# A change to a kernel

A Trainium2 kernel in raw Bass. Each change is traced through the code before it is run; then its result is given, and at the end why.

## The inputs

From the reference program:

~~~python
D_MODEL = 1024
BATCH = 1
SEQ = 512
DEPTH = 2
CTX_LEN = 256
GRID_W = 64
HEAD_DIM = 64
N_HEADS_A = (D_MODEL // 2) // HEAD_DIM
N_KV_A = N_HEADS_A // 4
GQA_GROUP = N_HEADS_A // N_KV_A
WINDOW = 128
BLOCK = 128
BAND = BLOCK + 2 * WINDOW
CONV_CH = D_MODEL // 4
CONV_W = 3
DIFF_DIM = 32
N_HEADS_C = (D_MODEL // 4) // (2 * DIFF_DIM)
N_EXPERTS = 16
EXPERT_FF = D_MODEL
CAPACITY_FACTOR = 2
ROPE_THETA = 10000.0
EPS = 1e-6
NEG_INF = -1e30
A_Q = N_HEADS_A * HEAD_DIM
A_KV = N_KV_A * HEAD_DIM
C_QK = N_HEADS_C * 2 * DIFF_DIM
C_V = N_HEADS_C * 2 * DIFF_DIM
PROJ_SPLITS = (A_Q, A_KV, A_KV, CONV_CH, CONV_CH, CONV_CH, C_QK, C_QK, C_V)
PROJ_DIM = A_Q + 2 * A_KV + 3 * CONV_CH + 2 * C_QK + C_V
MIX_DIM = A_Q + CONV_CH + C_V
kernel_name = 'hybrid_parallel_heads_ec_moe_dit'
_drawn_inputs = setup_inputs
def setup_inputs(seed: int = 0) -> dict:
    key = jax.random.key(seed)
    ks = jax.random.split(key, 20)
    D = D_MODEL
    f32 = jnp.float32
    def nrm(k, shape, s):
        return jax.random.normal(k, shape, f32) * s
    return {
        'x': nrm(ks[0], (BATCH, SEQ, D), 1.0),
        'c': nrm(ks[1], (BATCH, D), 1.0),
        'ctx': nrm(ks[2], (BATCH, CTX_LEN, D), 1.0),
        'c_ctx': nrm(ks[3], (D,), 1.0),
        'w_ada': nrm(ks[4], (DEPTH, D, 6 * D), 0.5 * D ** -0.5),
        'b_ada': nrm(ks[5], (DEPTH, 6 * D), 0.02),
        'norm1': 1.0 + nrm(ks[6], (DEPTH, D), 0.02),
        'norm2': 1.0 + nrm(ks[7], (DEPTH, D), 0.02),
        'w_in': nrm(ks[8], (DEPTH, D, PROJ_DIM), D ** -0.5),
        'w_out': nrm(ks[9], (DEPTH, MIX_DIM, D), MIX_DIM ** -0.5),
        'attn_sink': nrm(ks[10], (DEPTH, N_HEADS_A), 0.5),
        'conv_w': nrm(ks[11], (DEPTH, CONV_W, CONV_CH), CONV_W ** -0.5),
        'diff_lambda': nrm(ks[12], (DEPTH, 4, DIFF_DIM), 0.1),
        'diff_subln': 1.0 + nrm(ks[13], (DEPTH, 2 * DIFF_DIM), 0.02),
        'router': nrm(ks[14], (DEPTH, D, N_EXPERTS), D ** -0.5),
        'w_gate': nrm(ks[15], (DEPTH, N_EXPERTS, D, EXPERT_FF), D ** -0.5),
        'w_up': nrm(ks[16], (DEPTH, N_EXPERTS, D, EXPERT_FF), D ** -0.5),
        'w_down': nrm(ks[17], (DEPTH, N_EXPERTS, EXPERT_FF, D), EXPERT_FF ** -0.5),
        'norm_final': 1.0 + nrm(ks[18], (D,), 0.02),
    }
def setup_inputs(seed=0):
    import zlib
    import numpy as np
    out = dict(_drawn_inputs(seed))
    spreads = {}
    factors = {'norm1': 5.367,
     'norm2': 6.235,
     'attn_sink': 8.0,
     'diff_subln': 190.915,
     'norm_final': 23.819,
     'diff_lambda': 2.739}
    for name, (base, spread) in spreads.items():
        noise = np.random.default_rng([zlib.crc32(name.encode()), seed]).standard_normal(out[name].shape)
        drawn = base * np.exp(spread * noise) if base else spread * noise
        out[name] = __import__('jax').numpy.asarray(drawn.astype(out[name].dtype))
    for name, factor in factors.items():
        out[name] = (out[name] * factor).astype(out[name].dtype)
    return out
~~~

## The kernel

This version passes the check below. Parts that the changes do not touch are left out, as marked.

~~~python
import math
from contextlib import ExitStack
import numpy as np
import concourse.bass as bass
from concourse import mybir
F32 = mybir.dt.float32
F32R = mybir.dt.float32r
BF16 = mybir.dt.bfloat16
U32 = mybir.dt.uint32
ALU = mybir.AluOpType
ACT = mybir.ActivationFunctionType
AX_X = mybir.AxisListType.X
P = 128
# ... lines 14 to 17 left out
RING = 12
SLOT = 2048
HEAD = 64
DIFF = 32
CAPACITY_FACTOR = 2
CONV_W = 3
SMALL_LOADS = 10
def rope_tables(seq):
    pos = np.arange(seq)
    parts = []
# ... lines 28 to 31 left out
        for axis in ((pos // GRID_W).astype(np.float32), (pos % GRID_W).astype(np.float32)):
# ... lines 33 to 39 left out
def build_program(nc, x, c, ctx, c_ctx, w_ada, b_ada, norm1, norm2, w_in, w_out, attn_sink, conv_w,
                  diff_lambda, diff_subln, router, w_gate, w_up, w_down, norm_final, rope, out):
    DEPTH, D, PROJ = w_in.shape
    SEQ, CTX = x.shape[1], ctx.shape[1]
    NX, NC = SEQ // P, CTX // P
    NB = NX + NC
    T = NB * P
    KD = D // P
    NE = router.shape[2]
    F = w_gate.shape[3]
    KF = F // P
    CAPX, CAPC = CAPACITY_FACTOR * SEQ // NE, CAPACITY_FACTOR * CTX // NE
    CAP = CAPX + CAPC
# ... lines 53 to 59 left out
    UNITS_E = 12
    es = ExitStack()
    def sb(name, shape, dt=F32):
        return es.enter_context(nc.sbuf_tensor(name, shape, dt))
    def sem(name):
        return es.enter_context(nc.semaphore(name))
    res = nc.dram_tensor("residual", (T, D), F32, kind="Internal").ap()
    xnd = nc.dram_tensor("normed_rows", (T, D), F32, kind="Internal").ap()
    ring = sb("ring", [P, RING, SLOT])
    arena_at = nc.sbuf_base
    arena = sb("arena", [P, 25348])
    BIG = 7680
    def area(off, *dims):
        n = int(np.prod(dims))
        ap = arena[:, off:off + n]
        if len(dims) == 2:
            ap = ap.rearrange("p (a b) -> p a b", a=dims[0])
        return ap
# ... lines 78 to 94 left out
    upad = area(WK, 2, PADX + PADC)
    ytmp = area(WK + 1544, PADX + PADC - 2)
    n_x = [area(BIG + 8448 + D * n, D) for n in range(3)]
    n_n = [area(BIG + 8448 + 3072 + D * n, D) for n in range(2)]
    n_j = area(BIG + 8448 + 5120, D)
    o_x = [area(BIG + D * n, D) for n in range(3)]
    o_n = [area(BIG + 3072 + D * n, D) for n in range(2)]
    o_h = [area(BIG + 5120 + D * n, 8, P) for n in range(2)]
# ... lines 103 to 109 stand in the diff
    work = area(BIG + 16128, SEQ)
# ... lines 111 to 125 stand in the diff
    halves = sb("halves", [P, P])
    sel = sb("sel", [48, NE])
    eps = sb("eps", [P, 1])
    packr = arena[0:62, 0:P]
    packb = arena[0:96, P:2 * P]
    pack = sb("pack", [P, 62])
    bcol = sb("bcol", [P, DEPTH, 48])
    cs = sb("cs", [P, KD, 2])
    modrow = sb("modrow", [2, 512])
    mod = sb("mod", [P, DEPTH, 48, 2])
    acol = sb("acol", [P, DEPTH, 2, KD, 2])
# ... lines 137 to 139 left out
    lam2 = sb("lam2", [P, DEPTH, 2])
    nlam = sb("nlam", [P, DEPTH])
    sublc = sb("sublc", [P, DEPTH])
    stat = sb("stat", [P, 3, NB])
    smx = sb("smx", [P, 3, 8])
    rout = sb("rout", [P, DEPTH, KD, NE])
    aff = sb("aff", [P, NB, NE])
    affm = sb("affm", [P, 2, NB])
# ... lines 148 to 160 stand in the diff
        return psum[:, b * 512 + off:b * 512 + off + n]
    units = []
    where = {}
    def plan(key, srcs):
        where[key] = len(units)
# ... lines 166 to 186 left out
    free = sem("ring_free")
    landed = [sem(f"ring_landed{s}") for s in range(RING)]
    def slot(n, k):
        return ring[:, n % RING, :].rearrange("p (k m) -> p k m", k=k)
    def arrive(e, n):
        e.wait_ge(landed[n % RING], 16 * (n // RING + 1))
# ... lines 193 to 221 left out
    def plink(e, ins):
        chains["p"] += 1
        ins.then_inc(pch, 1)
        e.wait_ge(pch, chains["p"])
# ... lines 226 to 252 left out
    ATT = [attention(l) for l in range(DEPTH)]
    def signals(l):
        nu, ni, n = len(ATT[l][1]), len(ATT[l][0]), nq(l)
        s = dict.fromkeys("xn rt nt hd ha kvc ta ke vdc tb kde".split(), NB)
        s |= dict.fromkeys("pa pb".split(), NB - 1)
        s |= dict.fromkeys("rope ropeb".split(), NX)
        s |= dict.fromkeys("qe qde x1 ort orc oxn ot od oa lg".split(), n)
        s |= dict.fromkeys("S nm exp scaled".split(), nu)
# ... lines 261 to 271 stand in the diff
        return s
    SIGNALS = [signals(l) for l in range(DEPTH)]
    stage_sem = {name: sem(name) for name in SIGNALS[0]}
    class Layer:
        def __init__(self, l):
            self.base = {name: sum(SIGNALS[j][name] for j in range(l)) for name in stage_sem}
        def __getitem__(self, name):
            return stage_sem[name]
        def __call__(self, name, value):
            return stage_sem[name], value + self.base[name]
    LS = [Layer(l) for l in range(DEPTH)]
# ... lines 283 to 302 left out
    GATE0, UP, GATE, DOWN, DOWN_LAST = 0, 4, 8, 12, 8
    PAIR_LOOPS = (NE - 2) // 2
    def unit_no(l, e, m):
        return e * UNITS_E + (where[("exp", l)] + m)
# ... lines 307 to 311 left out
    def column(t, e):
        return t[:, e:e + 1] if isinstance(e, int) else t[:, bass.ds(e, 1)]
# ... lines 314 to 316 left out
    def _(sp):
        def load(n):
            if n >= RING:
                sp.wait_ge(free, n - RING + 1)
            src, k = units[n]
            sp.dma_start(slot(n, k), src).then_inc(landed[n % RING], 16)
        n = 0
        sp.wait_ge(s_cload, 16 * SMALL_LOADS)
        for l in range(DEPTH):
            base = where[("exp", l)]
            while n < base:
                if l and n == where[("win", l)] + 3:
                    for j in range(3):
                        sp.wait_ge(*LS[l](f"nx{j}", 16))
# ... lines 331 to 333 left out
            def load_matrix(which, expert, e, m0):
                for q in range(4):
                    m = base + m0 + q
                    sp.wait_ge(free, unit_no(l, e, m0 + q) + (1 - RING))
                    src = wv[which][expert, q] if isinstance(expert, int) else wv[which][bass.ds(expert, 1), q]
                    sp.dma_start(slot(m, 2), src).then_inc(landed[m % RING], 16)
# ... lines 340 to 344 left out
            load_matrix(1, NE - 1, NE - 1, UP)
            load_matrix(2, NE - 1, NE - 1, DOWN_LAST)
            n = base + UNITS_E * NE
    @block.gpsimd
    def _(pool):
        pool.memset(ident[:], 0.0)
        pool.memset(identb[:], 0.0)
        pool.memset(masks[:], 0.0)
# ... lines 353 to 358 stand in the diff
        for t in (ident, identb):
            pool.affine_select(out=t[:], in_=t[:], compare_op=ALU.not_equal, fill=1.0, base=0,
                               pattern=[[-1, P]], channel_multiplier=1)
        pool.affine_select(out=masks[:, 0, :], in_=masks[:, 0, :], compare_op=ALU.is_ge, fill=MASKED, base=0,
                           pattern=[[1, P]], channel_multiplier=-1)
        pool.affine_select(out=masks[:, 1, :], in_=masks[:, 1, :], compare_op=ALU.is_ge, fill=MASKED, base=0,
                           pattern=[[-1, P]], channel_multiplier=1)
        plink(pool, pool.affine_select(out=sel[:], in_=sel[:], compare_op=ALU.not_equal, fill=1.0, base=0,
                                       pattern=[[-1, NE]], channel_multiplier=1))
        pool.affine_select(out=sel[:], in_=sel[:], compare_op=ALU.not_equal, fill=1.0, base=-32,
                           pattern=[[-1, NE]], channel_multiplier=1).then_inc(s_const, 1)
        for l in range(DEPTH):
            L = LS[l]
            def rows(b):
                if l == 0:
                    return x[0, toks(b), :] if b < NX else ctx[0, (b - NX) * P:(b - NX + 1) * P, :]
# ... lines 375 to 380 stand in the diff
                    pool.wait_ge(*L("xn", t - 2))
                pool.dma_start(n_x[t % 3], rows(t)).then_inc(L[f"nx{t % 3}"], 16)
                if t == 2:
# ... lines 384 to 389 left out
            for t in range(nq(l)):
                pool.wait_ge(*L("x1", t + 1))
                pool.dma_start(res[toks(t), :], o_x[t % 3]).then_inc(L[f"stx{t % 3}"], 16)
# ... lines 393 to 398 left out
                pool.wait_ge(*L(f"stx{j}", 16 * len(range(j, nq(l), 3))))
            for j in range(2):
                pool.wait_ge(*L(f"stn{j}", 16 * len(range(j, nq(l), 2))))
# ... lines 402 to 407 stand in the diff
                                        ).then_inc(L["gat"], 16)
            gather()
            pool.wait_ge(*L("gat", 16))
            pool.wait_ge(*L("xt", 1))
            plink(pool, pool.tensor_copy(gidx[0:n_tok, :], iT[0:n_tok, 1:2]))
            gather()
# ... lines 414 to 441 stand in the diff
        pool.dma_start(g1row[0], norm_final.rearrange("(a n) -> a n", a=1).broadcast_to([P, D])).then_inc(s_nf, 16)
        for t in range(3):
            pool.dma_start(o_x[t], res[toks(t), :]).then_inc(f_in[t % 3], 16)
        for t in range(NX):
            pool.wait_ge(f_out, t + 1)
            pool.dma_start(out[0, toks(t), :], o_x[t % 3]).then_inc(s_end, 16)
            if t + 3 < NX:
                pool.wait_ge(s_end, 16 * (t + 1))
                pool.dma_start(o_x[t % 3], res[toks(t + 3), :]).then_inc(f_in[t % 3], 16)
        pool.wait_ge(s_end, 16 * NX)
    @block.scalar
    def _(act):
# ... lines 454 to 469 left out
        act.activation(cs[:].rearrange("p k s -> p s k"), pack[:, 0:16].rearrange("p (s k) -> p s k", s=2),
                       ACT.Silu).then_inc(s_cs, 1)
# ... lines 472 to 474 left out
        for l in range(DEPTH):
            L = LS[l]
            for i in range(NB + 2):
# ... lines 478 to 489 left out
                if 1 <= i <= NB:
# ... lines 491 to 504 left out
                    act.activation(v_sb[:, t, :], bank(kb, P, P), ACT.Copy).then_inc(L["kvc"], 1)
# ... lines 506 to 529 left out
            for cc in range(2):
# ... lines 531 to 533 left out
                act.activation(upad[:, cc, 1:1 + SEQ], bank(2 + cc), ACT.Copy).then_inc(L["cu"], 1)
            items, us = ATT[l]
            for i in range(len(us) + 2):
                if i < len(us):
# ... lines 538 to 541 left out
                    act.activation(prob[i % 4][:, 0:u.width], bank(2 * (i % 2), u.width), ACT.Exp,
                                   bias=smx[:, 0, i % 8:i % 8 + 1], accum_out=smx[:, 1, i % 8:i % 8 + 1]
                                   ).then_inc(L["exp"], 1)
                if i >= 2 and us[i - 2].item.last == i - 2:
# ... lines 546 to 550 left out
                    act.activation(PT[it.m % 2][:, 0:n, :], bank(4, n * P).rearrange("p (a m) -> p a m", a=n),
                                   ACT.Copy).then_inc(L["c4"], 1)
# ... lines 553 to 562 left out
            for i in range(nq(l) + 1):
# ... lines 564 to 572 left out
                if i >= 1:
# ... lines 574 to 577 left out
                    for k in range(4, 8):
                        ins = act.activation(o_h[t % 2][:, k, :], bank(5, P, (k - 4) * P), ACT.Identity,
                                             bias=mod[:, l, 24 + k, s:s + 1], scale=acol[:, l, 1, k, s:s + 1])
                    ins.then_inc(L["oa"], 1)
                if i < nq(l):
                    t = i
                    act.wait_ge(*L("orc", t + 1))
# ... lines 585 to 620 stand in the diff
            act.activation(stat[:, 1, t:t + 1], stat[:, 0, t:t + 1], ACT.Sqrt, bias=eps[:], scale=1.0 / D
                           ).then_inc(f_rms, 1)
    @block.tensor
    def _(pe):
        mm, tr = pe.matmul, pe.transpose
        pe.wait_ge(s_const, 1)
        pe.wait_ge(s_cload, 16 * SMALL_LOADS)
        tr(bank(0, 62), packr, ident[0:62, 0:62])
        tr(bank(1, 96), packb, ident[0:96, 0:96]).then_inc(s_pack, 1)
        pe.wait_ge(s_cs, 1)
        def ada_mm(gi):
            l, g = ada_order[gi]
            if gi:
                pe.wait_ge(s_col, gi)
            n = where[("ada", l, g)]
            for k in range(KD):
# ... lines 637 to 640 left out
                if k % 4 == 3:
                    ins.then_inc(free, 1)
        def ada_tr(gi):
            pe.wait_ge(s_row, gi + 1)
# ... lines 645 to 647 left out
        for gi in range(4):
            ada_mm(gi)
            ada_tr(gi)
        for l in range(DEPTH):
            L = LS[l]
            last = l == DEPTH - 1
            win = where[("win", l)]
            for i in range(NB + 2):
# ... lines 656 to 664 left out
                if 1 <= i <= NB:
# ... lines 666 to 673 left out
                    for j in range(3):
# ... lines 675 to 681 left out
                        if t == (NX if last and j < 2 else NB) - 1:
                            ins.then_inc(free, 1)
                        elif j == 2:
                            ins.then_inc(L["pa"], 1)
                if i >= 2:
# ... lines 687 to 697 left out
                    tr(bank(7, P), rk[t % 2], ident[:]).then_inc(L["ta"], 1)
            for i in range(NB + 1):
                if i < NB:
# ... lines 701 to 706 left out
                    for j in range(3):
# ... lines 708 to 715 left out
                        if t == (NX if last and j < 1 else NB) - 1:
                            ins.then_inc(free, 1)
# ... lines 718 to 734 left out
            for j in range(6):
# ... lines 736 to 749 left out
                ins.then_inc(free if cc else L["pc"], 1)
# ... lines 751 to 754 left out
            for i in range(len(us) + 3):
                if i < len(us):
                    u, it = us[i], us[i].item
                    if i >= 2:
                        pe.wait_ge(*L("exp", i - 1))
# ... lines 760 to 785 left out
                if 2 <= i < len(us) + 2 and us[i - 2].item.last == i - 2:
                    it = us[i - 2].item
                    pe.wait_ge(*L("scaled", it.last + 1))
# ... lines 789 to 815 left out
            for r in range(1 if last else 2):
                for k in range(KD):
                    ins = mm(bank(4 + 2 * r, P, k * P), mod[:, l, 16 + k, r:r + 1].broadcast_to([P, P]), ident[:],
# ... lines 819 to 821 left out
            for cc in range(2):
                ins = mm(bank(2 * cc), halves[:], sqd[:, cc, 0:SEQ], start=True, stop=True)
                if not last:
                    ins = mm(bank(2 * cc + 1, CTX), halves[:], sqd[:, cc, SEQ:T], start=True, stop=True)
# ... lines 826 to 836 stand in the diff
            if l == 0:
                pe.wait_ge(s_rout, 16 * DEPTH)
            for i in range(nq(l) + 2):
                if i < nq(l):
# ... lines 841 to 843 left out
                    for k in range(KD):
# ... lines 845 to 849 left out
                        if t == nq(l) - 1 and k % 2 == 1:
                            ins.then_inc(free, 1)
                    if t < nq(l) - 1:
                        ins.then_inc(L["po"], 1)
                if 1 <= i <= nq(l):
                    t = i - 1
                    pe.wait_ge(*L("oxn", t + 1))
                    if t == 0:
                        pe.wait_ge(*L("gxe", 2 if last else 3))
# ... lines 859 to 864 left out
                if i >= 2:
# ... lines 866 to 868 left out
                    for k in range(KD):
                        ins = mm(bank(6, NE, t * NE), o_h[t % 2][:, k, :], rout[:, l, k, :], start=k == 0, stop=k == KD - 1)
                    ins.then_inc(L["lg"], 1)
            NR = NE if last else 48
            pe.wait_ge(*L("aff", 1))
            for b in range(NX):
# ... lines 875 to 925 stand in the diff
        dlink(dve, dve.memset(halves[:], 0.0))
        for h in (0, 64):
            dve.memset(halves[h:h + 64, h:h + 64], 1.0 / HEAD)
# ... lines 929 to 931 left out
        for l in range(DEPTH):
# ... lines 933 to 935 left out
        dve.sem_inc(s_packc, 1)
        dve.tensor_reduce(lam2[:].rearrange("p l j -> p (l j)"), lamp[:].rearrange("p l j d -> p (l j) d"),
                          axis=AX_X, op=ALU.add).then_inc(s_lamx, 1)
# ... lines 939 to 941 left out
        def ada_row(gi):
            l, g = ada_order[gi]
            if gi:
                dve.wait_ge(s_adaT, gi)
            dve.wait_ge(free, where[("ada", l, g)] + 2)
            dve.tensor_copy(modrow[:], psum[0:2, 7 * 512:]).then_inc(s_row, 1)
        def ada_col(gi):
            l, g = ada_order[gi]
            dve.wait_ge(s_adaT, gi + 1)
            tt(mod[:, l, 4 * g:4 * g + 4, :], bank(7, 8).rearrange("p (j s) -> p j s", s=2),
               bcol[:, l, 4 * g:4 * g + 4].unsqueeze(2).broadcast_to([P, 4, 2]), ALU.add).then_inc(s_col, 1)
            if g in (3, 9):
                which = 0 if g == 3 else 1
                dve.wait_ge(s_col, gi + 1)
                c0 = 8 if g == 3 else 32
                n0 = 16 + 16 * which + 8 * l
                stt(acol[:, l, which], mod[:, l, c0:c0 + 8, :], 1.0,
                    pack[:, n0:n0 + 8].unsqueeze(2).broadcast_to([P, 8, 2]), ALU.add, ALU.mult).then_inc(s_acol, 1)
        for gi in range(4):
# ... lines 961 to 973 left out
        for l in range(DEPTH):
            L = LS[l]
            last = l == DEPTH - 1
            dve.wait_ge(*L("tab", 16))
            for i in range(NB + 2):
                if i < NB:
# ... lines 980 to 984 left out
                    ts(n_n[t % 2], n_x[t % 3], stat[:, 2, t:t + 1], None, ALU.mult).then_inc(L["xn"], 1)
# ... lines 986 to 990 left out
                if 1 <= i <= NB and i - 1 < NX:
# ... lines 992 to 1006 left out
                    tt(rk[t % 2], rk[t % 2], rtmp[:, 0:P], ALU.add).then_inc(L["rope"], 1)
                if i >= 2:
# ... lines 1009 to 1012 left out
                    dve.tensor_copy(kTp[64:128, 1, toks(t)], psum[64:128, 3584:3712]).then_inc(L["ke"], 1)
            for i in range(NB + 1):
                if i < NX:
# ... lines 1016 to 1026 left out
                    tt(rq[t % 2], rq[t % 2], rtmp, ALU.add).then_inc(L["ropeb"], 1)
# ... lines 1028 to 1038 left out
            for cc in range(2):
# ... lines 1040 to 1045 left out
                tt(r, r, bank(2 + cc), ALU.mult).then_inc(L["cuc"], 1)
            dve.wait_ge(*L("cuc", 2))
            for cc in range(2):
# ... lines 1049 to 1055 left out
                tt(convo[:, cc, 0:SEQ], ytmp[:, 0:SEQ], bank(2 + cc), ALU.mult).then_inc(L["cy"], 1)
                dve.wait_ge(*L("cy", cc + 1))
            items, us = ATT[l]
            for i in range(len(us) + 3):
# ... lines 1060 to 1063 left out
                if 1 <= i <= len(us):
                    j = i - 1
                    u = us[j]
                    dve.wait_ge(*L("exp", j + 1))
                    r, w = smx[:, 2, j % 8:j % 8 + 1], u.width - (u.item.kind == "W")
                    dlink(dve, dve.reciprocal(r, smx[:, 1, j % 8:j % 8 + 1]))
                    if u.j == 0:
                        ts(prob[j % 4][:, 0:w], prob[j % 4][:, 0:w], r, None, ALU.mult).then_inc(L["scaled"], 1)
                    else:
                        dlink(dve, tt(r, r, nlam[:, l:l + 1], ALU.mult))
                        p0 = prob[(j - 1) % 4][:, 0:w]
                        stt(p0, prob[j % 4][:, 0:w], r, p0, ALU.mult, ALU.add).then_inc(L["scaled"], 1)
# ... lines 1076 to 1086 left out
                    dve.tensor_copy(mixc((6 if it.kind == "D" else 0) + it.h // 2)[:, toks(it.b)], bank(6, P)
                                    ).then_inc(L["mix"], 1)
# ... lines 1089 to 1092 left out
            for r in range(1 if last else 2):
                dve.wait_ge(*L("gx", r + 1))
                dve.tensor_copy(g1row[r], bank(4 + 2 * r, D)).then_inc(L["gxe"], 1)
            tq = nq(l) * P
            dve.wait_ge(*L("drt", 1))
# ... lines 1098 to 1106 stand in the diff
                    dve.wait_ge(*done_o(l, t))
                    dve.wait_ge(*L(f"ox{t % 3}", 16 * (t // 3 + 1)))
                    dlink(dve, tt(o_t, bank(2 * (t % 2), D), g1row[stream(t)], ALU.mult))
                    tt(o_x[t % 3], o_x[t % 3], o_t, ALU.add).then_inc(L["x1"], 1)
# ... lines 1111 to 1130 left out
            tt(av, lgt, per_block(0), ALU.subtract).then_inc(L["asub"], 1)
# ... lines 1132 to 1137 left out
            tt(aff48[:, :, 0:NE], aff[:, 0:NX, :], affm[:, 1, 0:NX].unsqueeze(2).broadcast_to([P, NX, NE]),
               ALU.mult).then_inc(L["aff"], 1)
            NR = NE if last else 48
            wk = work[0:NR, :]
            dve.wait_ge(*L("aT", 1))
            dlink(dve, dve.tensor_copy(wk, psum[0:NR, 3584:4096]))
            for r in range(CAPX // 8):
                v8, i8 = vals[0:NR, 8 * r:8 * r + 8], idx[0:NR, 8 * r:8 * r + 8]
# ... lines 1146 to 1239 stand in the diff
            dlink(dve, dve.reciprocal(stat[:, 2, t:t + 1], stat[:, 1, t:t + 1]))
            stt(o_x[t % 3], o_x[t % 3], stat[:, 2, t:t + 1], g1row[0], ALU.mult, ALU.mult).then_inc(f_out, 1)
    es.close()
_INS = ["x", "c", "ctx", "c_ctx", "w_ada", "b_ada", "norm1", "norm2", "w_in", "w_out", "attn_sink", "conv_w",
        "diff_lambda", "diff_subln", "router", "w_gate", "w_up", "w_down", "norm_final"]
def kernel(**inputs):
# ... lines 1246 to 1249 left out
    shape = inputs["x"].shape
# ... lines 1251 to 1257 left out
~~~

## The check

Each version is built for the chip and then run in the instruction-level simulator with its race detector on. The run must end, and the outputs must be finite and agree with the reference within bounds. A version can fail by a data race, a semaphore race, a deadlock, NaN or inf, wrong values, a read of memory that it has not written, or a refusal by the build. The simulator fills memory that was never written with NaN and refuses most reads of bytes that still belong to an earlier tile.

## Change 1, to the kernel above

~~~diff
--- before.py
+++ after.py
@@ -103,7 +103,6 @@
     g1row = [area(BIG + 7168, D), area(BIG + 8192, D)]
     o_t = area(BIG + 9216, D)
     xg = area(BIG + 10240, D)
-    xsf = area(BIG + 11264, 8, CAP)
     sg = area(BIG + 12032, F)
     hrow = area(BIG + 13056, F)
     yg = area(BIG + 14080, D)
@@ -111,15 +110,8 @@
     g2row = area(BIG + 16640, D)
     srt = area(WK, 2, T)
     sqd = area(4 * T, 2, T)
-    def part(name, off, *shape):
-        return nc.alloc_sbuf_tensor_at(name, [P, *shape], F32R, offset=arena_at + 4 * off)
-    DEPTH_SPLIT = 3
-    whi = [part(f"whi{n}", SLOT * n, 2, D) for n in range(DEPTH_SPLIT)]
-    wlo = [part(f"wlo{n}", SLOT * (DEPTH_SPLIT + n), 2, D) for n in range(DEPTH_SPLIT)]
-    xhi = [part(f"xhi{n}", BIG + 5120 + 8 * CAP * n, 8, CAP) for n in range(2)]
-    xlo = [part(f"xlo{n}", BIG + 5120 + 8 * CAP * (2 + n), 8, CAP) for n in range(2)]
-    hhi = part("hhi", BIG + 8192, 8, CAP)
-    hlo = part("hlo", BIG + 8192 + 8 * CAP, 8, CAP)
+    xs = [area(BIG + 5120 + 8 * CAP * n, 8, CAP) for n in range(2)]
+    hTs = area(BIG + 5120 + 16 * CAP, 6, P)
     ident = sb("ident", [P, P])
     identb = sb("identb", [P, P], BF16)
     masks = sb("masks", [P, 2, P], BF16)
@@ -148,13 +140,15 @@
     aff48 = sb("aff48", [P, NX, 48])
     vals = sb("vals", [48, CAPX])
     idx = sb("idx", [48, CAPX], U32)
-    vpad = sb("vpad", [48, CAP])
-    ipad = sb("ipad", [48, CAP])
-    gT = sb("gT", [CAP, NE])
+    vpad = sb("vpad", [48, P])
+    ipad = sb("ipad", [48, P])
+    hpad = sb("hpad", [48, P])
+    gT = sb("gT", [P, 2, NE])
     iT = sb("iT", [CAP, NE], U32)
-    gcur = sb("gcur", [CAP, 1])
+    jT = sb("jT", [P, 2, NE], U32)
+    gcur = sb("gcur", [P, 2])
     gidx = sb("gidx", [CAP, 1], U32)
-    sidx = sb("sidx", [CAP, 1], U32)
+    sidx = sb("sidx", [P, 2], U32)
     perch = sb("perch", [1, 4, 2])
     psum = es.enter_context(nc.psum_tensor("psum", [P, 4096], F32))
     def bank(b, n=512, off=0):
@@ -261,11 +255,11 @@
         s |= dict.fromkeys("T c4 AV".split(), ni)
         s |= dict.fromkeys("kz cu cuc cy".split(), 2)
         s |= dict.fromkeys("dsq dss drt dsub asub aexp aff aT pad rows ri".split(), 1)
-        s |= dict.fromkeys("xt xs gc silu he th hh hs yg".split(), NE)
+        s |= dict.fromkeys("xt xm xs gc silu he th hs yg".split(), NE)
         gates = 3 if l < DEPTH - 1 else 2
         s |= dict(tab=16, pc=3, c5=ATT[l][0][-1].over, mix=ni // 2, gx=gates, gxe=gates, po=n - 1,
-                  gat=16 * NE, sc=16 * NE, yf=NE + 1, gi=2 * (NE - 2),
-                  xm=3 * NE, hi=UNITS_E * NE, used=UNITS_E * NE + DEPTH_SPLIT)
+                  gat=16 * NE, sc=16 * NE, sk=16 * NE if l < DEPTH - 1 else 0, yf=NE + 1,
+                  gi=gates * (NE - 2))
         s |= {f"nx{j}": 16 * len(range(j, NB, 3)) for j in range(3)}
         s |= {f"{name}{j}": 16 * len(range(j, n, 3)) for j in range(3) for name in ("ox", "stx")}
         s |= {f"stn{j}": 16 * len(range(j, n, 2)) for j in range(2)}
@@ -353,6 +347,7 @@
         pool.memset(sel[:], 0.0)
         pool.memset(eps[:], EPS)
         pool.memset(vpad[:], 0.0)
+        pool.memset(hpad[:], 0.0)
         pool.memset(perch[:], 0.0)
         pool.memset(aff48[:], -1.0)
         plink(pool, pool.memset(ipad[:], 0.0))
@@ -375,6 +370,7 @@
                 return res[toks(b), :]
             if l:
                 pool.wait_ge(*LS[l - 1]("sc", 16 * NE))
+                pool.wait_ge(*LS[l - 1]("sk", 16 * NE))
             pool.dma_start(ropet, rope).then_inc(L["tab"], 16)
             for t in range(NB):
                 if t >= 3:
@@ -402,6 +398,8 @@
             n_tok = CAP if l < DEPTH - 1 else CAPX
             pool.wait_ge(*L("ri", 1))
             plink(pool, pool.tensor_copy(gidx[0:n_tok, :], iT[0:n_tok, 0:1]))
+            halves_of = res.rearrange("t (h n) -> (t h) n", h=2)
+            quarters_of = res.rearrange("t (j n) -> (t j) n", j=4)
             def gather():
                 pool.indirect_dma_start(out=xg[0:n_tok, :], out_offset=None, in_=xnd,
                                         in_offset=bass.IndirectOffsetOnAxis(ap=gidx[0:n_tok, 0:1], axis=0)
@@ -414,28 +412,45 @@
             pool.sem_inc(L["yf"], 1)
             def idle(n):
                 return pool.tensor_tensor(perch[:, n, :], perch[:, 3, :], perch[:, 3, :], ALU.add)
-            def add_rows():
-                pool.indirect_dma_start(out=res, out_offset=bass.IndirectOffsetOnAxis(ap=sidx[0:n_tok, 0:1], axis=0),
-                                        in_=yg[0:n_tok, :], in_offset=None, compute_op=ALU.add
+            def add_latent():
+                pool.indirect_dma_start(out=halves_of,
+                                        out_offset=bass.IndirectOffsetOnAxis(ap=sidx[:, 0:1], axis=0),
+                                        in_=yg[:, 0:512], in_offset=None, compute_op=ALU.add
                                         ).then_inc(L["sc"], 16)
+            def add_context():
+                pool.indirect_dma_start(out=quarters_of,
+                                        out_offset=bass.IndirectOffsetOnAxis(ap=sidx[:, 1:2], axis=0),
+                                        in_=yg[:, 512:768], in_offset=None, compute_op=ALU.add
+                                        ).then_inc(L["sk"], 16)
+            both = l < DEPTH - 1
+            gi_e = 3 if both else 2
             with pool.Fori(0, NE - 2) as e:
                 pool.wait_ge(*L("gat", e * 16 + 32))
                 pool.wait_ge(*L("xt", e + 2))
                 pool.tensor_copy(gidx[0:n_tok, :], iT[0:n_tok, bass.ds(e + 2, 1)]).then_inc(L["gi"], 1)
-                pool.wait_ge(*L("gi", e * 2 + 1))
+                pool.wait_ge(*L("gi", e * gi_e + 1))
                 idle(0)
                 gather()
                 pool.wait_ge(*L("yg", e + 1))
-                pool.tensor_copy(sidx[0:n_tok, :], iT[0:n_tok, bass.ds(e, 1)]).then_inc(L["gi"], 1)
-                pool.wait_ge(*L("gi", e * 2 + 2))
+                pool.tensor_copy(sidx[:, 0:1], jT[:, 0, bass.ds(e, 1)]).then_inc(L["gi"], 1)
+                if both:
+                    pool.tensor_copy(sidx[:, 1:2], jT[:, 1, bass.ds(e, 1)]).then_inc(L["gi"], 1)
+                pool.wait_ge(*L("gi", e * gi_e + gi_e))
                 idle(1)
-                add_rows()
+                add_latent()
+                if both:
+                    add_context()
+                    pool.wait_ge(*L("sk", e * 16 + 16))
+                    idle(1)
                 pool.wait_ge(*L("sc", e * 16 + 16))
                 idle(2).then_inc(L["yf"], 1)
             for e in (NE - 2, NE - 1):
                 pool.wait_ge(*L("yg", e + 1))
-                plink(pool, pool.tensor_copy(sidx[0:n_tok, :], iT[0:n_tok, e:e + 1]))
-                add_rows()
+                plink(pool, pool.tensor_copy(sidx[:], jT[:, :, e]))
+                add_latent()
+                if both:
+                    add_context()
+                    pool.wait_ge(*L("sk", e * 16 + 16))
                 pool.wait_ge(*L("sc", e * 16 + 16))
                 idle(2).then_inc(L["yf"], 1)
         pool.wait_ge(*LS[DEPTH - 1]("sc", 16 * NE))
@@ -585,36 +600,14 @@
                     act.activation(o_n[t % 2], o_x[t % 3], ACT.Copy, scale=stat[:, 2, t:t + 1]).then_inc(L["oxn"], 1)
             act.wait_ge(*L("asub", 1))
             act.activation(aff[:, 0:nq(l), :], aff[:, 0:nq(l), :], ACT.Exp).then_inc(L["aexp"], 1)
-            def high(e, m0, *quarters):
-                for q in quarters:
-                    m = base + m0 + q
-                    act.wait_ge(landed[m % RING], e * 16 + 16 * (m // RING + 1))
-                    act.wait_ge(*L("used", e * UNITS_E + (m0 + q + 1)))
-                    act.activation(whi[(m0 + q) % DEPTH_SPLIT][:], slot(m, 2), ACT.Copy).then_inc(L["hi"], 1)
-            def silu(e, value):
-                act.wait_ge(*L("used", value + DEPTH_SPLIT))
-                act.activation(sg[0:CAP, :], psum[0:CAP, 1024:2048], ACT.Silu).then_inc(L["silu"], 1)
-            def high_h(e):
-                act.wait_ge(*L("th", e + 1))
-                act.activation(hhi[:], psum[:, 0:1024].rearrange("p (f m) -> p f m", f=8)[:, :, 0:CAP], ACT.Copy
-                               ).then_inc(L["hh"], 1)
-            base = where[("exp", l)]
-            high(0, GATE0, 0, 1, 2, 3)
+            n_col = 512 if l == DEPTH - 1 else 768
+            def silu(e, units_done):
+                act.wait_ge(free, units_done)
+                act.activation(sg[:, 0:n_col], psum[:, 1024:1024 + n_col], ACT.Silu).then_inc(L["silu"], 1)
             for e, _ in body_experts(act):
-                high(e, UP, 0)
-                silu(e, e * UNITS_E + UP if isinstance(e, int) and e == 0 else e * UNITS_E + (GATE + 4 - UNITS_E))
-                high(e, UP, 1, 2, 3)
-                high(e, GATE, 0, 1, 2, 3)
-                high(e, DOWN, 0)
-                high_h(e)
-                high(e, DOWN, 1, 2, 3)
-            e = NE - 1
-            high(e, UP, 0)
-            silu(e, e * UNITS_E + (GATE + 4 - UNITS_E))
-            high(e, UP, 1, 2, 3)
-            high(e, DOWN_LAST, 0, 1, 2)
-            high_h(e)
-            high(e, DOWN_LAST, 3)
+                silu(e, unit_no(l, e, UP) if isinstance(e, int) and e == 0
+                     else unit_no(l, e, GATE + 4 - UNITS_E))
+            silu(NE - 1, unit_no(l, NE - 1, GATE + 4 - UNITS_E))
         for t in range(NX):
             act.wait_ge(f_in[t % 3], 16 * (t // 3 + 1))
             alink(act, act.activation(o_n[t % 2], o_x[t % 3], ACT.Square, accum_out=stat[:, 0, t:t + 1]))
@@ -826,11 +819,14 @@
             ins.then_inc(L["dss"], 1)
             pe.wait_ge(*L("gxe", 1))
             for k in range(KD):
-                ins = mm(psum[0:CAPX, 2048 + k * P:2048 + (k + 1) * P], mod[:, l, 40 + k, 0:1].broadcast_to([P, CAPX]),
+                r0, c0 = 64 * (k // 4), 2048 + (k % 4) * P
+                ins = mm(psum[r0:r0 + CAPX, c0:c0 + P], mod[:, l, 40 + k, 0:1].broadcast_to([P, CAPX]),
                          ident[:], start=True, stop=True)
-                if not last:
-                    ins = mm(psum[CAPX:CAP, 2048 + k * P:2048 + (k + 1) * P],
-                             mod[:, l, 40 + k, 1:2].broadcast_to([P, CAPC]), ident[:], start=True, stop=True)
+            if not last:
+                for k in range(KD):
+                    r0, c0 = 32 * (k // 2), 2560 + (k % 2) * P
+                    ins = mm(psum[r0:r0 + CAPC, c0:c0 + P], mod[:, l, 40 + k, 1:2].broadcast_to([P, CAPC]),
+                             ident[:], start=True, stop=True)
             ins.then_inc(L["gx"], 1)
             wo = where[("wout", l)]
             pe.wait_ge(*L("dsub", 1))
@@ -875,51 +871,72 @@
                 ins = tr(psum[0:NR, 3584 + b * P:3584 + (b + 1) * P], aff48[:, b, 0:NR], ident[:])
             ins.then_inc(L["aT"], 1)
             pe.wait_ge(*L("pad", 1))
-            mm(psum[0:CAP, 3584:3584 + NE], vpad[0:NR, :], sel[0:NR, :], start=True, stop=True)
-            mm(psum[0:CAP, 3584 + NE:3584 + 2 * NE], ipad[0:NR, :], sel[0:NR, :], start=True, stop=True
+            mm(bank(7, NE), vpad[0:NE, :], sel[0:NE, :], start=True, stop=True)
+            mm(bank(7, NE, 2 * NE), hpad[0:NE, :], sel[0:NE, :], start=True, stop=True)
+            if not last:
+                mm(bank(7, NE, NE), vpad[32:48, :], sel[32:48, :], start=True, stop=True)
+                mm(bank(7, NE, 3 * NE), hpad[32:48, :], sel[32:48, :], start=True, stop=True)
+            mm(psum[0:CAP, 3584 + 4 * NE:3584 + 5 * NE], ipad[0:NR, 0:CAP], sel[0:NR, :], start=True, stop=True
                ).then_inc(L["rows"], 1)
             pe.wait_ge(*L("ri", 1))
-            pe.sem_inc(L["used"], DEPTH_SPLIT)
+            base = where[("exp", l)]
             def turn_rows(e):
                 pe.wait_ge(*L("gat", e * 16 + 16))
                 for k in range(KD):
                     ins = tr(bank(0, CAP, k * P), xg[0:CAP, k * P:(k + 1) * P], ident[0:CAP, 0:CAP])
                 ins.then_inc(L["xt"], 1)
-            def product(e, m0, b, hi, lo, between=None):
+            def product(e, m0, b, lhs, lhs_c, between=None):
                 for q in range(4):
                     if q == 2 and between:
                         between(e)
-                    pe.wait_ge(free, unit_no(l, e, m0 + q + 1))
-                    wh, wl = whi[(m0 + q) % DEPTH_SPLIT], wlo[(m0 + q) % DEPTH_SPLIT]
+                    m = base + m0 + q
+                    pe.wait_ge(landed[m % RING], e * 16 + 16 * (m // RING + 1))
                     for kk in range(2):
                         k = 2 * q + kk
-                        for a, w in ((hi, wh), (hi, wl), (lo, wh)):
+                        w = slot(m, 2)[:, kk, :]
+                        if last:
                             for n in range(2):
-                                ins = mm(psum[0:CAP, (b + n) * 512:(b + n + 1) * 512], a[:, k, :],
-                                         w[:, kk, n * 512:(n + 1) * 512], start=k == 0 and a is hi and w is wh,
-                                         stop=k == KD - 1 and a is lo)
-                    ins.then_inc(L["used"], 1)
-            def turn_h(e):
+                                ins = mm(psum[64 * n:64 * n + 64, b * 512:(b + 1) * 512], lhs(k),
+                                         w[:, n * 512:(n + 1) * 512], start=k == 0, stop=k == KD - 1)
+                        else:
+                            for n in range(2):
+                                for g in range(2):
+                                    r0 = 64 * n + 32 * g
+                                    ins = mm(psum[r0:r0 + 32, b * 512:(b + 1) * 512], lhs(k)[:, 32 * g:32 * g + 32],
+                                             w[:, n * 512:(n + 1) * 512], start=k == 0, stop=k == KD - 1)
+                            for j in range(4):
+                                ins = mm(psum[32 * j:32 * j + 32, (b + 1) * 512:(b + 1) * 512 + 256], lhs_c(k),
+                                         w[:, j * 256:(j + 1) * 256], start=k == 0, stop=k == KD - 1)
+                    ins.then_inc(free, 1)
+            def turn_gated(e):
                 pe.wait_ge(*L("he", e + 1))
-                for f in range(KF):
-                    ins = tr(bank(0, CAP, f * P), hrow[0:CAP, f * P:(f + 1) * P], ident[0:CAP, 0:CAP])
+                for f in range(4 if last else 6):
+                    ins = tr(bank(0, P, f * P), hrow[:, f * P:(f + 1) * P], ident[:])
                 ins.then_inc(L["th"], 1)
+            def latent_in(par):
+                return lambda k: xs[par][:, k, 0:CAPX]
+            def context_in(par):
+                return lambda k: xs[par][:, k, CAPX:CAP]
+            def latent_mid(k):
+                return hTs[:, k % 4, 64 * (k // 4):64 * (k // 4) + 64]
+            def context_mid(k):
+                return hTs[:, 4 + k % 2, 32 * (k // 2):32 * (k // 2) + 32]
             turn_rows(0)
             pe.wait_ge(*L("xs", 1))
-            product(0, GATE0, 2, xhi[0], xlo[0])
+            product(0, GATE0, 2, latent_in(0), context_in(0))
             for e, par in body_experts(pe):
                 turn_rows(e + 1)
-                product(e, UP, 4, xhi[par], xlo[par])
+                product(e, UP, 4, latent_in(par), context_in(par))
                 pe.wait_ge(*L("xs", e + 2))
                 pe.wait_ge(*L("silu", e + 1))
-                product(e, GATE, 2, xhi[1 - par], xlo[1 - par], turn_h)
+                product(e, GATE, 2, latent_in(1 - par), context_in(1 - par), turn_gated)
                 pe.wait_ge(*L("hs", e + 1))
-                product(e, DOWN, 6, hhi, hlo)
+                product(e, DOWN, 6, latent_mid, context_mid)
             e = NE - 1
-            product(e, UP, 4, xhi[1], xlo[1])
-            turn_h(e)
+            product(e, UP, 4, latent_in(1), context_in(1))
+            turn_gated(e)
             pe.wait_ge(*L("hs", e + 1))
-            product(e, DOWN_LAST, 6, hhi, hlo)
+            product(e, DOWN_LAST, 6, latent_mid, context_mid)
     @block.vector
     def _(dve):
         tt, ts, stt = dve.tensor_tensor, dve.tensor_scalar, dve.scalar_tensor_tensor
@@ -1098,9 +1115,9 @@
             dlink(dve, dve.reciprocal(srt[:, :, 0:tq], srt[:, :, 0:tq]))
             stt(hT[:, 6:8, 0:tq], hT[:, 6:8, 0:tq], sublc[:, l:l + 1], srt[:, :, 0:tq], ALU.mult, ALU.mult
                 ).then_inc(L["dsub"], 1)
-            n_tok = CAPX if last else CAP
             dve.wait_ge(*L("gx", 2 if last else 3))
-            dve.tensor_copy(g2row[0:n_tok, :], psum[0:n_tok, 2048:3072]).then_inc(L["gxe"], 1)
+            n_col = 512 if last else 768
+            dve.tensor_copy(g2row[:, 0:n_col], psum[:, 2048:2048 + n_col]).then_inc(L["gxe"], 1)
             for i in range(nq(l) + 1):
                 if i < nq(l):
                     t = i
@@ -1146,94 +1163,65 @@
                 dlink(dve, dve.max(v8, wk))
                 dlink(dve, dve.max_index(i8, v8, wk))
                 dlink(dve, dve.match_replace(wk, v8, wk, -1.0))
-            dve.tensor_copy(vpad[0:NE, 0:CAPX], vals[0:NE, :])
+            for h in range(2):
+                dve.tensor_copy(vpad[0:NE, 64 * h:64 * h + 64], vals[0:NE, :])
+                ts(hpad[0:NE, 64 * h:64 * h + 64], idx[0:NE, :], 2.0, float(h), ALU.mult, ALU.add)
             if not last:
-                dve.tensor_copy(vpad[32:48, CAPX:CAP], vals[32:48, 0:CAPC])
+                for j in range(4):
+                    dve.tensor_copy(vpad[32:48, 32 * j:32 * j + 32], vals[32:48, 0:CAPC])
+                    ts(hpad[32:48, 32 * j:32 * j + 32], idx[32:48, 0:CAPC], 4.0, float(4 * SEQ + j), ALU.mult, ALU.add)
                 ts(ipad[32:48, CAPX:CAP], idx[32:48, 0:CAPC], float(SEQ), None, ALU.add)
             dve.tensor_copy(ipad[0:NE, 0:CAPX], idx[0:NE, :]).then_inc(L["pad"], 1)
+            n_set = 1 if last else 2
             dve.wait_ge(*L("rows", 1))
-            dve.tensor_copy(gT[:, 0:NE], psum[0:CAP, 3584:3584 + NE])
-            dve.tensor_copy(iT[:, 0:NE], psum[0:CAP, 3584 + NE:3584 + 2 * NE]).then_inc(L["ri"], 1)
+            dve.tensor_copy(gT[:, 0:n_set, :], bank(7, n_set * NE).rearrange("p (s e) -> p s e", e=NE))
+            dve.tensor_copy(jT[:, 0:n_set, :], bank(7, n_set * NE, 2 * NE).rearrange("p (s e) -> p s e", e=NE))
+            dve.tensor_copy(iT[:, 0:NE], psum[0:CAP, 3584 + 4 * NE:3584 + 5 * NE]).then_inc(L["ri"], 1)
             dve.wait_ge(*L("ri", 1))
-            parts = [(0, 0, CAP)] if last else [(0, 0, CAPX), (1, CAPX, CAP)]
+            parts = [(0, 0, CAPX)] if last else [(0, 0, CAPX), (1, CAPX, CAP)]
             turned = psum[:, 0:1024].rearrange("p (k m) -> p k m", k=8)
-            base = where[("exp", l)]
-            def low(e, m0, *quarters):
-                for q in quarters:
-                    b = (m0 + q) % DEPTH_SPLIT
-                    dve.wait_ge(*L("hi", e * UNITS_E + (m0 + q + 1)))
-                    tt(wlo[b][:], slot(base + m0 + q, 2), whi[b][:].bitcast(F32), ALU.subtract).then_inc(free, 1)
-            def rows_in(e, par, *steps):
-                if 0 in steps:
-                    dve.wait_ge(*L("xt", e + 1))
-                    for s, a, b in parts:
-                        ins = tt(xsf[:, :, a:b], turned[:, :, a:b],
-                                 acol[:, l, 1, :, s:s + 1].broadcast_to([P, 8, b - a]), ALU.mult)
-                    ins.then_inc(L["xm"], 1)
-                if 1 in steps:
-                    dve.wait_ge(*L("xm", e * 3 + 1))
-                    for s, a, b in parts:
-                        ins = tt(xsf[:, :, a:b], xsf[:, :, a:b],
-                                 mod[:, l, 24:32, s:s + 1].broadcast_to([P, 8, b - a]), ALU.add)
-                    ins.then_inc(L["xm"], 1)
-                if 2 in steps:
-                    dve.wait_ge(*L("xm", e * 3 + 2))
-                    dve.tensor_copy(xhi[par][:], xsf).then_inc(L["xm"], 1)
-                if 3 in steps:
-                    dve.wait_ge(*L("xm", e * 3 + 3))
-                    tt(xlo[par][:], xsf, xhi[par][:].bitcast(F32), ALU.subtract).then_inc(L["xs"], 1)
-            def gated(e, up_done):
-                dve.wait_ge(*L("used", up_done + DEPTH_SPLIT))
+            def rows_in(e, par):
+                dve.wait_ge(*L("xt", e + 1))
+                for s, a, b in parts:
+                    ins = tt(xs[par][:, :, a:b], turned[:, :, a:b],
+                             acol[:, l, 1, :, s:s + 1].broadcast_to([P, 8, b - a]), ALU.mult)
+                ins.then_inc(L["xm"], 1)
+                dve.wait_ge(*L("xm", e + 1))
+                for s, a, b in parts:
+                    ins = tt(xs[par][:, :, a:b], xs[par][:, :, a:b],
+                             mod[:, l, 24:32, s:s + 1].broadcast_to([P, 8, b - a]), ALU.add)
+                ins.then_inc(L["xs"], 1)
+            def gated(e, units_done):
+                dve.wait_ge(free, units_done)
                 dve.wait_ge(*L("silu", e + 1))
-                tt(hrow[0:CAP, :], psum[0:CAP, 2048:3072], sg[0:CAP, :], ALU.mult).then_inc(L["he"], 1)
-            def low_h(e):
-                dve.wait_ge(*L("hh", e + 1))
-                tt(hlo[:], turned[:, :, 0:CAP], hhi[:].bitcast(F32), ALU.subtract).then_inc(L["hs"], 1)
-            def gate_column(e):
-                dve.tensor_copy(gcur[:], column(gT, e)).then_inc(L["gc"], 1)
-            def rows_out(e, down_done):
+                tt(hrow[:, 0:n_col], psum[:, 2048:2048 + n_col], sg[:, 0:n_col], ALU.mult).then_inc(L["he"], 1)
+            def hidden_out(e):
+                dve.wait_ge(*L("th", e + 1))
+                dve.tensor_copy(hTs[:, 0:n_col // P, :], psum[:, 0:n_col].rearrange("p (f m) -> p f m", m=P)
+                                ).then_inc(L["hs"], 1)
+            def rows_out(e, units_done):
+                dve.wait_ge(*L("yf", e + 1))
+                dve.tensor_copy(gcur[:, 0:n_set], gT[:, 0:n_set, e] if isinstance(e, int)
+                                else gT[:, 0:n_set, bass.ds(e, 1)]).then_inc(L["gc"], 1)
                 dve.wait_ge(*L("gc", e + 1))
-                dve.wait_ge(*L("yf", e + 1))
-                dve.wait_ge(*L("used", down_done + DEPTH_SPLIT))
-                stt(yg[0:n_tok, :], psum[0:n_tok, 3072:4096], gcur[0:n_tok, :], g2row[0:n_tok, :], ALU.mult, ALU.mult
-                    ).then_inc(L["yg"], 1)
-            rows_in(0, 0, 0, 1, 2, 3)
-            low(0, GATE0, 0, 1, 2, 3)
+                dve.wait_ge(free, units_done)
+                ins = stt(yg[:, 0:512], bank(6), gcur[:, 0:1], g2row[:, 0:512], ALU.mult, ALU.mult)
+                if not last:
+                    ins = stt(yg[:, 512:768], bank(7, 256), gcur[:, 1:2], g2row[:, 512:768], ALU.mult, ALU.mult)
+                ins.then_inc(L["yg"], 1)
+            rows_in(0, 0)
             for e, par in body_experts(dve):
-                later = not (isinstance(e, int) and e == 0)
-                low(e, UP, 0)
-                if later:
-                    gate_column(e - 1)
-                low(e, UP, 1)
-                rows_in(e + 1, 1 - par, 0)
-                low(e, UP, 2)
-                if later:
-                    rows_out(e - 1, e * UNITS_E + (DOWN + 4 - UNITS_E))
-                rows_in(e + 1, 1 - par, 1)
-                low(e, UP, 3)
-                rows_in(e + 1, 1 - par, 2)
-                low(e, GATE, 0)
-                rows_in(e + 1, 1 - par, 3)
-                low(e, GATE, 1)
-                gated(e, e * UNITS_E + (UP + 4))
-                low(e, GATE, 2, 3)
-                low(e, DOWN, 0)
-                low_h(e)
-                low(e, DOWN, 1, 2, 3)
+                if not (isinstance(e, int) and e == 0):
+                    rows_out(e - 1, unit_no(l, e, DOWN + 4 - UNITS_E))
+                rows_in(e + 1, 1 - par)
+                gated(e, unit_no(l, e, UP + 4))
+                hidden_out(e)
             e = NE - 1
-            low(e, UP, 0, 1)
-            gate_column(e - 1)
-            low(e, UP, 2)
-            rows_out(e - 1, e * UNITS_E + (DOWN + 4 - UNITS_E))
-            low(e, UP, 3)
+            rows_out(e - 1, unit_no(l, e, DOWN + 4 - UNITS_E))
+            gated(e, unit_no(l, e, UP + 4))
+            hidden_out(e)
             dve.wait_ge(*L("yg", e))
-            gate_column(e)
-            low(e, DOWN_LAST, 0, 1)
-            gated(e, e * UNITS_E + (UP + 4))
-            low(e, DOWN_LAST, 2)
-            low_h(e)
-            low(e, DOWN_LAST, 3)
-            rows_out(e, e * UNITS_E + (DOWN_LAST + 4))
+            rows_out(e, unit_no(l, e, DOWN_LAST + 4))
         dve.wait_ge(s_nf, 16)
         for t in range(NX):
             dve.wait_ge(f_rms, t + 1)
~~~

### Trace

1. Hunks in order.
 - Areas: `xsf` and the F32R split parts go. `xs[0..1]` and `hTs` arrive in the arena.
 - Small tensors: `vpad`, `ipad` widen; `hpad`, `jT` are new; `gT`, `gcur`, `sidx` change shape.
 - Signals: `xm` becomes NE, `sk` is new, `gi` becomes `gates*(NE-2)`; `hi`, `hh`, `used` go.
 - Pool: memset of `hpad`, a wait on `sk`, and two scatters over half rows and quarter rows.
 - ACT: only `silu` remains, waiting on `free`.
 - PE: gate rows packed over partitions; split row matmuls in bank 7; plain fp32 products that increment `free`.
 - DVE: `g2row`, index pads, `rows_in`, `gated`, `hidden_out`, `rows_out`.

2. Sizes: CAPX = 64, CAPC = 32, CAP = 96. `xs[0]` is BIG+5120..5888, `xs[1]` ends at 6656, `hTs` at 7424. `g1row[0]` starts at BIG+7168, so 256 columns overlap. Does a `g1row` write meet a live `hTs`? In a layer, `g1row` is last read by DVE before "x1", and DVE itself writes `hTs` later. The final DMA of `norm_final` follows `pool.wait_ge(*LS[DEPTH - 1]("sc", 16 * NE))`, hence yg 16, hence the last down product. `xs` lies over `o_h`, whose PE readers carry "lg" ahead of the routing DVE consumes. The overlaps are ordered.

3. SBUF sum. Ring 98304 + arena 101392 = 199696 bytes. Listed small tensors: halves to acol 4348; lam2 to affm 1656; aff48 to perch 3188; ident, identb, masks 1280. That gives 210168 of about 212992 usable. About 2.8 KB remain for lines 137 to 139, which are left out, and padding. Growth is near 1 KB. The total cannot be formed, so this stays a small risk.

4. Gate rows. For the latent stream k = 0..7 goes to partitions 64*(k//4), bank 4 columns (k%4)*128. For context, k goes to 32*(k//2), bank 5 columns (k%2)*128. A start clears bits, not data, so completed neighbours survive, as the Trainium skill's PSUM page states. Banks 4 and 5 were read under `gxe` 1, which PE waits on. `g2row` row 64h+i then holds columns h*512 onward: consistent with `yg`.

5. Indices. `hpad` gives 2*idx+h at column 64h+i, and 4*idx+2048+j at 32j+i. With SEQ = 512 the latter is 4*(512+idx)+j, a row of `quarters_of`. The largest is 3071, exact in fp32. `sel` has its second identity at rows 32..47 through `base=-32`. Bank 7 columns: 0 and 16 for gates, 32 and 48 for indices, 64 for `iT`; the DVE reads match. In the last layer `jT[:, 1]` is not rewritten, but layer 0 wrote it, and only column 0 of `sidx` is used.

6. Do the row matmuls collide? `vpad[0:NE]` sits in row tile 0 and `vpad[32:48]` in row tile 32, both with K = 16 and both into bank 7. The Trainium skill's PSUM page says different row tiles may not access one bank at once, and software must synchronise them. No semaphore separates `hpad[0:NE]` from `vpad[32:48]`; both are on PE's queue. Issue order alone does not answer that warning. Whether the simulator's detector treats two PE writes this way is not shown. This stays open as a possible B.

7. Product legality. With `last` false, outputs are 32 partitions at 0, 32, 64, 96 with K = 128: column tiles, which may share a bank over disjoint partitions. Each start clears its own quadrant and bank; no two open groups share one. With `last`, 64 partitions at 0 and 64. All operands are F32. All 128 partitions that `silu` and `gated` read are written.

8. Layout of the hidden rows. `hrow[64n+i, 128f+p]` is hidden column 512n+128f+p. After the transpose `hTs[:, k % 4, 64 * (k // 4)...]` gives k = 4n+f. Context: k = 2j+g picks block 4+g and columns 32j. Both agree with w row k.

9. Counts. Expert 0: GATE0 units 0..3, `silu` waits base+4; UP ends at base+8, `gated` waits `unit_no(l, e, 8)`. Expert 7: `silu` waits base+84, which is GATE of trip 6 (80..83); `rows_out(6)` waits base+88, DOWN 84..87. Expert 15: UP 184..187, DOWN_LAST 188..191, wait base+192. `landed` adds 16 per expert on a slot, since 12 units equal RING. SP waits on `free` to reuse a slot, and PE increments it on the last matmul reading the unit.

10. Reuse. PE at `product(e, GATE, ...)` waits silu e+1 before writing banks 2 and 3. `turn_gated` waits he e+1, so UP of e+1 may rewrite banks 4 and 5. `turn_rows` of the next trip follows hs, so banks 0 and 1 are read. DOWN into 6 and 7 follows hs e+1, which DVE issues after `rows_out(e-1)` on its FIFO. `xs[1-par]` is rewritten after xt e+2, past UP(e-1). `sg` is rewritten after GATE(e-1), inside which PE waited he. No open pair appears.

11. Pool. `gi` in layer 0: trip 0 reaches 1, then 3; trip 13 ends at 42 = 3*14. In layer 1 it is 2 per trip. `yf` starts at 1 and grows after both `sk` and `sc`, so `rows_out(e)` with `yf` e+1 cannot rewrite `yg` under a scatter. `sidx` likewise. Gather of e+1 is issued in trip e-1, which needs yg e-1 from DVE trip e-1: no cycle.

12. Two scatters in flight: `add_latent()` then `add_context()` with no wait between, both read-modify-write on `res`. The DMA page warns that an accumulate beside another access of the same bytes loses data. Latent rows lie below token 512 and context rows at or above it, so the bytes are disjoint; indices from the top-k are distinct. A detector that takes the whole tensor for an indirect access would object; one that takes the actual rows would not. Next layer's reads wait on both `sc` and `sk`.

13. Shape: in loop trips `gcur[:, 0:n_set]` is [P, 2] while `gT[:, 0:n_set, bass.ds(e, 1)]` is [P, 2, 1]. Element counts agree per partition. Whether the builder insists on equal ranks is not shown; nothing printed refuses it.

14. Removed names: every printed wait on "hi", "used" and "hh" leaves with its increments. `gcur` is written, then waited on through "gc", before `stt` reads it. `xm` e+1 sits between the multiply and the add.

15. Weighing: no certain fault was found. Open items are the two row tiles into bank 7, the concurrent scatters, the copy of unequal rank and the narrow space. The riskiest new access is the scatter pair on `res`, closed by `float(4 * SEQ + j)` keeping its rows apart and by `pool.wait_ge(*LS[l - 1]("sk", 16 * NE))`. The forecast is a pass, with a race as the leading alternative.

Verdict before the run: it passes the check (chance of passing: 71 in 100).

### Result

The version failed with a data race.

~~~text
PsumBankConflict: PSUM bank conflict (core 0): PE WRITE(psum) and the earlier PE WRITE(psum) both use PSUM bank 7, partitions 0-31, and nothing orders them: the earlier instruction is PE instruction #1858 and engine PE is only synchronized with PE instructions through #1856. PSUM collision: two Tensor Engine matmuls from different row tiles (stationary operands at SBUF partitions 0 and 32, tiling mode 32x128) write the same PSUM bank quadrant (partitions 0-127 and 0-127) without ordering. The PE array runs different row tiles of one tiling mode concurrently; on trn2 this is NRT error 1004 (PSUM_COLLISION) at 4 or more fp32 columns per matmul and silently wrong sums at 1-2 columns.
Prior Instruction I-4865 :  PE Matmult out=[dt.float32@psum_set+3616:[[4096, 128], [1, 16]]] in=[dt.float32@sel_set:[[16, 16], [1, 16]], dt.float32@hpad_set:[[128, 16], [1, 128]]] start_tensor_calc=True stop_tensor_calc=True tile_size=(32, 128) tile_position=(0, 0) 
Current Instruction I-4866 :  PE Matmult out=[dt.float32@psum_set+3600:[[4096, 128], [1, 16]]] in=[dt.float32@sel_set+512:[[16, 16], [1, 16]], dt.float32@vpad_set+4096:[[128, 16], [1, 128]]] start_tensor_calc=True stop_tensor_calc=True tile_size=(32, 128) tile_position=(32, 0) 
~~~

## Trying a fix

Step 6 found this and left it open: I-4865 (`hpad[0:NE]`, position 0, columns at 3616 = 3584 + 2 * NE) and I-4866 (`vpad[32:48]`, position 32, at 3600 = 3584 + NE) meet in bank 7. The repair keeps one row tile: `ident` over `NR` rows separates both streams.

~~~diff
--- before.py
+++ after.py
@@ -872,10 +872,7 @@
             ins.then_inc(L["aT"], 1)
             pe.wait_ge(*L("pad", 1))
-            mm(bank(7, NE), vpad[0:NE, :], sel[0:NE, :], start=True, stop=True)
-            mm(bank(7, NE, 2 * NE), hpad[0:NE, :], sel[0:NE, :], start=True, stop=True)
-            if not last:
-                mm(bank(7, NE, NE), vpad[32:48, :], sel[32:48, :], start=True, stop=True)
-                mm(bank(7, NE, 3 * NE), hpad[32:48, :], sel[32:48, :], start=True, stop=True)
-            mm(psum[0:CAP, 3584 + 4 * NE:3584 + 5 * NE], ipad[0:NR, 0:CAP], sel[0:NR, :], start=True, stop=True
+            mm(bank(7, NR), vpad[0:NR, :], ident[0:NR, 0:NR], start=True, stop=True)
+            mm(bank(7, NR, 4 * NE), hpad[0:NR, :], ident[0:NR, 0:NR], start=True, stop=True)
+            mm(psum[0:CAP, 3584 + 8 * NE:3584 + 9 * NE], ipad[0:NR, 0:CAP], sel[0:NR, :], start=True, stop=True
                ).then_inc(L["rows"], 1)
             pe.wait_ge(*L("ri", 1))
@@ -1175,7 +1172,9 @@
             n_set = 1 if last else 2
             dve.wait_ge(*L("rows", 1))
-            dve.tensor_copy(gT[:, 0:n_set, :], bank(7, n_set * NE).rearrange("p (s e) -> p s e", e=NE))
-            dve.tensor_copy(jT[:, 0:n_set, :], bank(7, n_set * NE, 2 * NE).rearrange("p (s e) -> p s e", e=NE))
-            dve.tensor_copy(iT[:, 0:NE], psum[0:CAP, 3584 + 4 * NE:3584 + 5 * NE]).then_inc(L["ri"], 1)
+            dve.tensor_copy(gT[:, 0:n_set, :],
+                            bank(7, n_set * 2 * NE).rearrange("p (s e) -> p s e", e=2 * NE)[:, :, 0:NE])
+            dve.tensor_copy(jT[:, 0:n_set, :],
+                            bank(7, n_set * 2 * NE, 4 * NE).rearrange("p (s e) -> p s e", e=2 * NE)[:, :, 0:NE])
+            dve.tensor_copy(iT[:, 0:NE], psum[0:CAP, 3584 + 8 * NE:3584 + 9 * NE]).then_inc(L["ri"], 1)
             dve.wait_ge(*L("ri", 1))
             parts = [(0, 0, CAPX)] if last else [(0, 0, CAPX), (1, CAPX, CAP)]
~~~

All three matmuls now start at partition 0, so no second row tile writes bank 7. Columns 0 to 15 and 32 to 47 hold the two gate sets, 64 to 79 and 96 to 111 the indices, 128 to 143 `iT`. Rows 16 to 31 of the pads are zero from the memsets. No semaphore or space is added. The two scatters on `res` and the copy into `gcur` of unequal rank remain untested and could show next. Chance of passing: 70 in 100.

The patched version failed with a data race.

~~~text
RaceCondition: Single-core race (core 0)
WRITE(perch) without proper synchronization with prior op WRITE(perch) which is Pool instruction #59, but this WRITE is only synchronized with Pool instructions through #58.
Prior Instruction I-763 :  PL TensorTensor wait:S[gi]>=R[Pool_tmp_760] out=[dt.float32@perch_set+2:[[8, 1], [1, 2]]] in=[dt.float32@perch_set+6:[[8, 1], [1, 2]], dt.float32@perch_set+6:[[8, 1], [1, 2]]] op=AluOpType.add 
Current Instruction I-773 :  PL TensorTensor wait:S[sk]>=R[Pool_tmp_770] out=[dt.float32@perch_set+2:[[8, 1], [1, 2]]] in=[dt.float32@perch_set+6:[[8, 1], [1, 2]], dt.float32@perch_set+6:[[8, 1], [1, 2]]] op=AluOpType.add 
~~~

### A second try, on top of the first

The bank 7 conflict is gone; another fault that it hid now shows. I-763 (Pool #59) is the `idle(1)` behind the last "gi" wait, and I-773 the `idle(1)` behind the wait on "sk". Both write `perch[:, 1, :]`. The wait on `gi_e` covers Pool only through #58, the second `sidx` copy; #59 raises no semaphore, and "sk" is raised by the DMA, so nothing orders the two writes. Change 1 set this off by using slot 1 twice in a trip. The repair can give the second write a slot whose earlier writer is already covered. `idle(0)` stands before both `sidx` copies, so the "gi" wait covers it, and the next trip's first "gi" wait covers the repeat. This keeps the wait and adds no space.

~~~diff
--- before.py
+++ after.py
@@ -442,5 +442,5 @@
                     add_context()
                     pool.wait_ge(*L("sk", e * 16 + 16))
-                    idle(1)
+                    idle(0)
                 pool.wait_ge(*L("sc", e * 16 + 16))
                 idle(2).then_inc(L["yf"], 1)
~~~

Slot 0 is written twice in a trip, each time after a "gi" wait on a copy issued behind the earlier write; slots 1 and 2 are written once. No count, size or semaphore changes. The run had reached the wait on "sk" in the loop, so the build accepted the `gcur` copy and the space. Values of the packed products, later trips and the last layer are still unproved; a third hidden fault is the main risk. Chance of passing: 77 in 100.

The patched version passed the check.

The run confirms that the patched version passes the check; it was not run on a chip. The patch cures both reported faults. One row tile now writes the gathered rows into bank 7, and `idle(0)` writes a slot whose earlier writer is already covered by a "gi" wait. No wait is added, and the packing and both scatters stay. The first try's diff passed only together with the second's.

## Why change 1 failed

The Trainium skill's PSUM page gives the first rule: different row tiles may not access one bank at the same time, and software must synchronise them. Disjoint columns do not help, because the collision goes by bank and quadrant. Before the change, one matmul such as `vpad[0:NR, :]` with `sel[0:NR, :]` gathered both streams from partition 0, so there was no second row tile. A chip would be harmed: each matmul writes 16 fp32 columns, and the page gives error 1004 from 4 upward.

The second rule is the detector's: two Pool writes to the same bytes need a semaphore wait or an explicit drain between them, and queue order does not count. Before the change `idle(1)` ran once a trip, and the "gi" waits of the next trip covered it. A chip is unlikely to be harmed here: both writes go to partition 0, so one Q7 core does both in turn, and both store the same sum of zeros.

The trace in hindsight. Step 6 found the first place and then let it go. It quoted the PSUM page's warning, saw that "No semaphore separates" the two matmuls, and still left it "open as a possible B" because the detector's view of two PE writes "is not shown". The page already said that software must synchronise different row tiles, and that two such writes into one bank and quadrant were measured to raise the collision. That was enough for a forecast of failure by a race. Step 15 then said "no certain fault was found", against that evidence, and called the scatter pair on `res` the riskiest new access.

Step 11 counted the Pool's signals but did not look at what `idle` writes. It passed over `idle(1)` used twice in one trip of layer 0, which the second run reported.

The patched version keeps step 12's concurrent scatters and step 13's copy of unequal rank, and it passed the check. Step 3's space proved no obstacle either.

To carry over. When small matmuls of one tiling mode with stationary operands at different 32-partition starts are packed into one PSUM bank and quadrant, check for a wait or an explicit drain between them, or give them separate banks or one row tile, as the patch does; disjoint columns and the TensorE queue's order do not protect them. When a wait is added by repeating a helper, check also which bytes the helper writes and what orders its two writes.
